# Two-layer trunk of two attentions, a state-space mixer and an MLP

A Trainium2 kernel in Tile, and a series of changes to it. Each change is traced through the code, then its result is given.

The kernel runs two layers over 544 tokens (512 prompt, 32 sample), held feature-major in "half" tiles and worked in two token halves of 272. Dense projections go through `unit`, which takes each operand as a high and a low F32R part and sums three products per block in a PSUM bank. The two attentions, the state-space scan and the gates are Python generators that `weave` steps by their progress and an estimate of TensorE time, so `weave` fixes the order in which the code writes its tiles. Cached key and value rows arrive by indirect DMA into the eight "kv" slots through `Cached`. Tile derives the semaphores from reads and writes, and each tag's slot count limits how many of its tiles are held at once.

## The inputs

The reference program's inputs, by name, type and shape:

~~~text
x_prompt: float32 [1, 512, 1024]
x_sample: float32 [8, 4, 1024]
cache_sb_k: float32 [2, 160, 128, 4, 64]
cache_sb_v: float32 [2, 160, 128, 4, 64]
cache_fox_k: float32 [2, 160, 128, 4, 64]
cache_fox_v: float32 [2, 160, 128, 4, 64]
cache_fox_logf: float32 [2, 160, 128, 4]
state_ssm: float32 [2, 8, 8, 64, 128]
state_conv: float32 [2, 8, 3, 1024]
page_table: int32 [8, 16]
norm1_g: float32 [2, 1024]
w_in: float32 [2, 1024, 6156]
b_forget: float32 [2, 4]
conv_w: float32 [2, 4, 1024]
conv_b: float32 [2, 1024]
dt_bias: float32 [2, 8]
a_log: float32 [2, 8]
d_skip: float32 [2, 8]
ssm_norm_g: float32 [2, 512]
w_sb_out: float32 [2, 256, 1024]
w_ssm_out: float32 [2, 512, 1024]
w_fox_out: float32 [2, 256, 1024]
w_o: float32 [2, 1024, 1024]
norm2_g: float32 [2, 1024]
w_up: float32 [2, 1024, 4096]
w_down: float32 [2, 4096, 1024]
final_norm_g: float32 [1024]
~~~

## The kernel

This version passes the check below. Parts that the changes do not touch are left out, as marked.

~~~python
from contextlib import ExitStack
import numpy as np
import concourse.bass as bass
import concourse.tile as tile
from concourse import mybir
F32 = mybir.dt.float32
F32R = mybir.dt.float32r
I32 = mybir.dt.int32
AF = mybir.ActivationFunctionType
OP = mybir.AluOpType
AX = mybir.AxisListType
PSUM = bass.MemoryType.PSUM
DRAM = bass.MemoryType.DRAM
P = 128
D = 1024
KD = D // P
DEPTH = 2
NP = 512
NB = 8
NQ = 4
NS = NB * NQ
T = NP + NS
TH = T // 2
PAST = 2048
PAGE = 128
NPG = PAST // PAGE
HD = 64
HALF = 4 * T
NEG = -1e30
EPS = 1e-6
COL_SB = 0
COL_FX = 768
COL_F = 1536
COL_Z = 1540
COL_XBC = 2052
COL_DT = 3076
COL_GATE = 3084
SLAB_SB, SLAB_FX, SLAB_SMALL, SLAB_Z, SLAB_XBC, SLAB_GATE = 0, 6, 12, 13, 17, 25
LR = NP + 3 + 7 * NB
LA = LR - 3
FFN = 4096
def _constants():
# ... lines 43 to 72 left out
    four = lambda m: np.tile(m, (4, 1))
# ... lines 74 to 83 left out
    add("rep", np.tile(np.eye(P).reshape(P, 4, 1, 32), (1, 1, 4, 1)).reshape(P, 512))
    add("ltri", same & (pg[:, None] < pg[None, :]))
    add("selh", np.arange(4)[:, None] == h[None, :])
    return np.ascontiguousarray(np.concatenate(parts, 1)), cols
def _slabs(w, kb, n):
    depth, rows, columns = w.shape
    w = w.reshape(depth, rows // (kb * P), kb, P, columns // n, n)
    return np.ascontiguousarray(w.transpose(0, 1, 4, 3, 2, 5).reshape(depth, -1, P, kb * n))
# ... lines 92 to 96 left out
NPC = _at
# ... lines 98 to 106 left out
def _layout(inputs):
    w = np.asarray(inputs["w_in"])
    cols = np.concatenate([np.arange(COL_SB, COL_F), np.arange(COL_F, COL_F + 32), np.arange(COL_DT, COL_DT + 96),
                           np.arange(COL_Z, COL_XBC), np.arange(COL_XBC, COL_DT), np.arange(COL_GATE, w.shape[2])])
    out = {"w_in": _slabs(w[:, :, cols], KD, P)}
    for name, kb, n in (("w_o", KD, P), ("w_up", KD, P), ("w_down", 4, 2 * P), ("w_ssm_out", 4, 2 * P),
                        ("w_sb_out", 2, 4 * P), ("w_fox_out", 2, 4 * P)):
        out[name] = _slabs(np.asarray(inputs[name]), kb, n)
    x = np.concatenate([np.asarray(inputs["x_prompt"]).reshape(NP, D), np.asarray(inputs["x_sample"]).reshape(NS, D)])
    out["x"] = np.ascontiguousarray(x.reshape(2, TH, 2, 4, P).transpose(0, 2, 4, 3, 1))
    h0 = np.asarray(inputs["state_ssm"])
    out["state_ssm"] = np.ascontiguousarray(h0.reshape(DEPTH, 4, 2, 512, P).transpose(0, 1, 4, 2, 3))
    c0 = np.asarray(inputs["state_conv"])
    out["state_conv"] = np.ascontiguousarray(c0.reshape(DEPTH, 24, 8, P).transpose(0, 3, 2, 1))
    out["params"] = _params(inputs)
    for name in ("cache_sb_k", "cache_fox_k"):
        k = np.asarray(inputs[name])
        k = k.reshape(*k.shape[:4], 2, 32)
        out[name] = np.ascontiguousarray(k.transpose(0, 1, 5, 3, 4, 2).reshape(-1, 1024))
    pt = np.asarray(inputs["page_table"])
    p = np.arange(P) // 32
    keys = pt.reshape(2, 4, NPG)[:, p].transpose(1, 2, 0).reshape(P, 2 * NPG)
    values = pt.reshape(NB, 4, 4)[:, :, p].transpose(2, 1, 0).reshape(P, 4 * NB)
    out["page_table"] = np.ascontiguousarray(np.concatenate([keys, values, pt.reshape(P, 1)], 1))
    return out
# ... lines 132 to 143 left out
def _trunk(ctx, tc, i, o, cc):
    nc = tc.nc
    act, dve, pool = nc.scalar, nc.vector, nc.gpsimd
    NPOOL = i["cache_sb_v"].shape[1]
    cst = ctx.enter_context(tc.tile_pool(name="cst", bufs=1))
    wp = ctx.enter_context(tc.tile_pool(name="wp", bufs=2))
    hp = ctx.enter_context(tc.tile_pool(name="hp", bufs=11))
    kvp = ctx.enter_context(tc.tile_pool(name="kvp", bufs=8))
    tr = ctx.enter_context(tc.tile_pool(name="tr", bufs=4))
    sm = ctx.enter_context(tc.tile_pool(name="sm", bufs=2))
    ps = ctx.enter_context(tc.tile_pool(name="ps", bufs=1, space=PSUM))
    dr = ctx.enter_context(tc.tile_pool(name="dr", bufs=2, space=DRAM))
    def half(dtype=F32):
        return hp.tile([P, HALF], dtype, tag="half", name="half")
    def blocks(t, n=4):
        return t[:, :n * T].rearrange("p (k t) -> p k t", t=T)
    class Feat:
        def __init__(self, n=KD, dtype=F32, now=True):
            self.n = n
            self.tiles = [blocks(half(dtype)) for _ in range(n // 4 if now else 0)]
        def at(self, k, t0, t1):
            return self.tiles[k // 4][:, k % 4, t0:t1]
    class View:
        def __init__(self, ap):
            self.ap, self.n = ap, ap.shape[1]
        def at(self, k, t0, t1):
            return self.ap[:, k, t0:t1]
    def kv(dtype=F32):
        return kvp.tile([P, 1024], dtype, tag="kv", name="kv")
    def trt():
        return tr.tile([P, 512], F32, tag="tr", name="tr", bufs=3)
    def tst():
        return tr.tile([P, 512], F32, tag="ts", name="ts", bufs=4)
    def gt():
        return tr.tile([P, TH], F32, tag="gt", name="gt", bufs=4)
    def rawt():
        return tr.tile([P, LR], F32, tag="raw", name="raw", bufs=5)
    BANKS = {"g": 2, "z": 2, "t": 1, "o": 1, "s": 1, "a": 1}
    def bank(tag):
        return ps.tile([P, 512], F32, tag=tag, name=tag, bufs=BANKS[tag])
    pe = {"t": 0.0}
    def mm(out, w, x, **kw):
        n = float(np.prod(x.shape[1:]))
        pe["t"] += n * (1 if x.dtype == F32R else 4) * out.shape[0] / P / 2400
        nc.tensor.matmul(out, w, x, **kw)
    def turned(out, x, one):
        pe["t"] += 0.1
        nc.tensor.transpose(out, x, one)
    def weave(*streams):
        live = [dict(g=g, n=n, a=a, b=b, done=0, at=0.0, cond=None) for g, n, a, b in streams]
        while live:
            held = [e for e in live if e["cond"] is None or e["cond"]()]
            ready = [e for e in held if e["at"] <= pe["t"]]
            if not ready:
                pe["t"] = min(e["at"] for e in held)
                continue
            s_ = min(ready, key=lambda e: e["a"] + (e["b"] - e["a"]) * e["done"] / e["n"])
            s_["done"] += 1
            try:
                r = next(s_["g"])
                s_["cond"] = r if callable(r) else None
                s_["at"] = 0.0 if callable(r) else pe["t"] + 0.3 * (r or 0.0)
            except StopIteration:
                live.remove(s_)
    def after(res, key):
        yield lambda: key in res
    def run(g):
        for _ in g:
            pass
    def some(g, n):
        for _ in range(n):
            yield next(g)
    def chain(*gs):
        for g in gs:
            yield from g
    act.preload_act_table_set("natural_log_exp_and_others")
    C = cst.tile([P, cc["reset"][0]], F32, name="C")
    x = Feat()
    nc.sync.dma_start(x.tiles[0][:, :, :TH], i["x"][0, 0])
    nc.scalar.dma_start(C[:, P:2 * P], i["consts"][:, P:2 * P])
    nc.sync.dma_start(x.tiles[1][:, :, :TH], i["x"][0, 1])
    PC = cst.tile([P, NPC + 6 * DEPTH], F32, name="PC")
    nc.scalar.dma_start(PC, i["params"])
    nc.gpsimd.dma_start(C[:, :P], i["consts"][:, :P])
    def cv(name, rows=P):
        a, b = cc[name]
        return C[:rows, a:b]
    ident, ones = cv("ident"), cv("ones")
    epsb = cst.tile([P, 1], F32, name="epsb")
    dve.memset(epsb, EPS)
    DSK = PC[:, NPC:NPC + 4 * DEPTH].rearrange("p (l k) -> p l k", l=DEPTH)
    FB = PC[:64, NPC + 4 * DEPTH:].rearrange("p (l n) -> p l n", l=DEPTH)
    sgnb = cst.tile([64, DEPTH], F32, name="sgnb")
    mulc = cst.tile([64, DEPTH], F32, name="mulc")
    idx = [cst.tile([P, 65], I32, name=f"idx{l}") for l in range(DEPTH)]
    def pc(name, l, k):
        c = PCOL[name, l] + k
        return PC[:, c:c + 1]
    def parameters():
        nc.sync.dma_start(C[:, 2 * P:], i["consts"][:, 2 * P:cc["reset"][0]])
        ptl = tr.tile([P, 65], I32, tag="ts", name="ptl", bufs=4)
        setup = trt()
        nc.gpsimd.dma_start(ptl, i["page_table"])
        pages = setup[:, 16:16 + 65]
        dve.tensor_copy(pages, ptl)
        for l in range(DEPTH):
            f = setup[:, 96 + 65 * l:96 + 65 * (l + 1)]
            dve.tensor_scalar(f[:, :64], pages[:, :64], float(l * NPOOL), 32.0, op0=OP.add, op1=OP.mult)
            dve.tensor_scalar(f[:, :64], f[:, :64], cv("rowbase"), None, op0=OP.add)
            dve.tensor_scalar(f[:, 64:], pages[:, 64:], float(l * NPOOL), None, op0=OP.add)
            dve.tensor_copy(idx[l], f)
        for l in range(DEPTH):
            dve.tensor_tensor(sgnb[:, l:l + 1], FB[:, l, 0:1], cv("fsgn", 64), op=OP.mult)
            act.activation(mulc[:, l:l + 1], FB[:, l, 1:2], AF.Exp)
            dve.tensor_scalar(mulc[:, l:l + 1], mulc[:, l:l + 1], -1.0, None, op0=OP.mult)
    krows = {c: i[c] for c in ("cache_sb_k", "cache_fox_k")}
    vrows = {c: i[c].rearrange("l n (s q) h d -> (l n s) (q h d)", q=4) for c in ("cache_sb_v", "cache_fox_v")}
    lrows = i["cache_fox_logf"].rearrange("l n s h -> (l n) (s h)")
    def gather(dst, rows, index):
        nc.gpsimd.indirect_dma_start(dst, None, rows, bass.IndirectOffsetOnAxis(ap=index, axis=0))
    def halves():
        return ((0, 0, TH), (1, TH, T))
    def split(hi, lo, src):
        act.copy(hi, src)
        dve.tensor_tensor(lo, src, hi.bitcast(F32), op=OP.subtract)
    def wsplit(raw, kb, n, keep=False):
        if keep:
            hi, lo = [kv(F32R).rearrange("p (k c) -> p k c", k=kb) for _ in range(2)]
        else:
            hi = wp.tile([P, kb, n], F32R, tag="wh", name="wh")
            lo = wp.tile([P, kb, n], F32R, tag="wl", name="wl")
# ... lines 275 to 277 left out
    def wslab(src, kb, n, keep=False):
        raw = wp.tile([P, kb, n], F32, tag="wr", name="wr", bufs=2)
        nc.sync.dma_start(raw, src.rearrange("p (k c) -> p k c", k=kb))
        return wsplit(raw, kb, n, keep)
    turn = {"n": 0, "tags": ("g",)}
    def unit(w, c0, x, s):
        hi, lo = w
        kb = hi.shape[1]
        t0, t1 = s * TH, (s + 1) * TH
        turn["n"] += 1
        acc = bank(turn["tags"][turn["n"] % len(turn["tags"])])[:, :TH]
        for k in range(kb):
            wh = hi[:, k, c0:c0 + P]
            mm(acc, wh, x[0].at(k, t0, t1), start=k == 0, stop=False)
            mm(acc, wh, x[1].at(k, t0, t1), start=False, stop=False)
        for k in range(kb):
            mm(acc, lo[:, k, c0:c0 + P], x[0].at(k, t0, t1), start=False, stop=k == kb - 1)
        return acc
    def soft(u, src):
        act.activation(u, src, AF.Abs)
        act.activation(u, u, AF.Exp, scale=-1.0)
        act.activation(u, u, AF.Ln, bias=1.0)
    def sigmoid(out, src):
        soft(out, src)
        dve.scalar_tensor_tensor(out, src, 0.0, out, op0=OP.min, op1=OP.subtract)
        act.activation(out, out, AF.Exp)
    def softplus(out, src):
        soft(out, src)
        dve.scalar_tensor_tensor(out, src, 0.0, out, op0=OP.max, op1=OP.add)
    def rsqrt(acc, scale):
        rb = gt()
        act.activation(rb, acc, AF.Ln, scale=scale, bias=epsb)
        act.activation(rb, rb, AF.Exp, scale=-0.5)
        return rb
    def rstd(ssq, scale, n, tag="g"):
        acc = bank(tag)[:, :n]
        mm(acc, ones, ssq)
        return rsqrt(acc, scale)
    def sumsq(ssq, x, k, s):
        src = x.at(k, s * TH, (s + 1) * TH)
        if k == 0:
            act.activation(ssq, src, AF.Square)
        else:
            q = tst()[:, :TH]
            act.activation(q, src, AF.Square)
            dve.tensor_tensor(ssq, ssq, q, op=OP.add)
    def scaled(h, x, gname, l, rb, s):
        t0, t1 = s * TH, (s + 1) * TH
        for k in range(KD):
            u = gt()
            dve.scalar_tensor_tensor(u, x.at(k, t0, t1), pc(gname, l, k), rb, op0=OP.mult, op1=OP.mult)
            split(h[0].at(k, t0, t1), h[1].at(k, t0, t1), u)
    def norm(h, x, gname, l, ssqs, s):
        scaled(h, x, gname, l, rstd(ssqs[s], 1.0 / D, TH, "t"), s)
    def ssq_tiles():
        t = sm.tile([P, T], F32, tag="ssq", name="ssq", bufs=1)
        return t[:, :TH], t[:, TH:], t
    h = Feat(dtype=F32R), Feat(dtype=F32R)
    idle = tr.tile([P, 512], F32R, tag="tr", name="idle", bufs=3)
    dve.memset(idle.bitcast(F32), 0.0)
    warm = bank("a")
    for n in 16 * (512,) + 4 * (TH,):
        mm(warm[:, :n], idle[:, :P], idle[:, :n])
    for s in range(2):
        acc = bank("t")[:, :TH]
        for k in range(KD):
            q = tst()[:, :TH]
            square = act.activation(q, x.at(k, s * TH, (s + 1) * TH), AF.Square)
            if s == 0 and k == 3:
                with tc.issue_after(square.ins):
                    for u in range(2):
                        nc.scalar.dma_start(x.tiles[u][:, :, TH:], i["x"][1, u])
            mm(acc, ones, q, start=k == 0, stop=k == KD - 1)
        scaled(h, x, "norm1_g", 0, rsqrt(acc, 1.0 / D), s)
    def qkv(res, l, col, h, ko, vo, vT, head):
        t = half()
        q = t[:, :2 * NP].rearrange("p (c t) -> p c t", t=NP)
        kT = t[:, 2 * NP:2 * NP + 2 * T].rearrange("p (c t) -> p c t", t=T)
        vn = tr.tile([P, 5, 256], F32, tag="vn", name="vn", bufs=2)
        qs = sm.tile([P, 2, NS], F32, tag="qs", name="qs")
        res.update(q=q, kT=kT, vn=vn, qs=qs)
        ws = []
        for m, s in [(m, s) for s in range(2) for m in range(head)] + [(m, s) for m in range(head, 6) for s in range(2)]:
            if s == 0:
                ws.append(wslab(i["w_in"][l, col + m], KD, P, 1 < m < head))
            c = m % 2
            for t0, t1 in ((s * TH, (s + 1) * TH),):
                a = unit(ws[m], 0, h, s)
                if m < 2:
                    act.mul(q[:, c, t0:min(t1, NP)], a[:, :min(t1, NP) - t0], 0.125)
                    if s:
                        act.mul(qs[:, c, :], a[:, NP - t0:], 0.125)
                elif m < 4:
                    act.copy(kT[:, c, t0:t1], a)
                else:
                    act.copy(vT[:, c, t0:t1], a)
                yield
        nc.sync.dma_start(o[ko][l], kT)
        for js in ((0, 1), (2, 3), (4,)):
            n = P if js[0] < 4 else NS
            b = bank("t")
            for m, j in enumerate(js):
                for c in range(2):
                    turned(b[:n, m * 256 + c * P:m * 256 + (c + 1) * P], vT[:, c, j * P:j * P + n], ident)
            dve.tensor_copy(vn[:n, js[0]:js[0] + len(js), :].rearrange("p j f -> p (j f)"), b[:n, :256 * len(js)])
            if js[0] < 4:
                yield
        nc.sync.dma_start(o["p_" + vo][l, 0].rearrange("(j p) h d -> p j (h d)", p=P), vn[:, :4, :])
        nc.sync.dma_start(o["s_" + vo][l].rearrange("b q h d -> (b q) (h d)"), vn[:NS, 4, :])
        res["whole"] = True
# ... lines 388 to 398 left out
    def fx_weights(w, z, n, cq, ck):
        dve.scalar_tensor_tensor(w[:, :n], z[:, :n], cq, ck[:, :n], op0=OP.add, op1=OP.subtract)
        diag(w[:, n - P:n], n - P, NEG, False)
        softmax(w[:, :n])
    def softmax(w):
        st = sm.tile([P, 2], F32, tag="st", name="st", bufs=4)
        dve.tensor_reduce(st[:, 0:1], w, axis=AX.X, op=OP.max, negate=True)
        act.activation(w, w, AF.Exp, bias=st[:, 0:1], accum_out=st[:, 1:2])
        dve.reciprocal(st[:, 1:2], st[:, 1:2])
        dve.tensor_scalar(w, w, st[:, 1:2], None, op0=OP.mult)
    def prompt_attention(r, y, weights):
        for c in range(2):
            wt = tr.tile([P, 2, 13 * P], F32, tag="pt", name="pt", bufs=1)
            for b in range(4):
                n = (b + 1) * P
                ws, zs = [], [bank("z") for _ in range(2)]
                for e in (1, 0):
                    hr = slice(64 * e, 64 * e + 64)
                    mm(zs[e][:, :n], r["q"][hr, c, b * P:(b + 1) * P], r["kT"][hr, c, :n])
                for e in range(2):
                    ws.append(trt())
                    weights(ws[e], zs[e], n, 2 * c + e, b)
                yield 12.0
                for e in range(2):
                    t = bank("t")
                    for k in range(b + 1):
                        turned(t[:, k * P:(k + 1) * P], ws[e][:, k * P:(k + 1) * P], ident)
                    to = wt[:, e, b * P:b * P + (3 * b + 1) * P].rearrange("p (k t) -> p k t", t=P)[:, ::3]
                    act.copy(to, t[:, :n].rearrange("p (k t) -> p k t", t=P))
                    yield 1.5
            acc = bank("o")
            for k in range(4):
                for e in (1, 0):
                    mm(acc[64 * e:64 * e + 64, k * P:], r["vn"][:, k, (2 * c + e) * 64:(2 * c + e) * 64 + 64],
                       wt[:, e, 4 * k * P:(3 * k + 4) * P], start=k == 0, stop=k == 3)
            act.copy(y[:, c, :NP], acc)
        r["prompt"] = True
    def sample_queries(qs):
        Q = sm.tile([P, 640], F32, tag="Q", name="Q", bufs=1)
        Qs = Q[:, :512].rearrange("p (c u r) -> p c u r", c=4, u=4)
        Qn = Q[:, 512:].rearrange("p (c r) -> p c r", c=4)
        pool.memset(Q, 0.0)
        rep = trt()
        nc.sync.dma_start(rep, i["consts"][:, cc["rep"][0]:cc["rep"][1]])
        b = bank("s")
        for c in range(2):
            for u in range(4):
                mm(b[:, (c * 4 + u) * NS:(c * 4 + u + 1) * NS],
                   rep[:, u * P:(u + 1) * P], qs[:, c, :])
        msk = cv("qsel").unsqueeze(1).unsqueeze(2).to_broadcast([P, 2, 4, 4])
        for c in range(2):
            for u in range(4):
                e = u // 2
                dve.tensor_tensor(
                    Qs[:, c::2, u, e * 16:e * 16 + 16].rearrange("p g (q a) -> p g q a", q=4),
                    b[:, (c * 4 + u) * NS:(c * 4 + u + 1) * NS].rearrange("p (g a q) -> p g q a", g=2, q=4),
                    msk, op=OP.mult)
            for e in range(2):
                r = slice(64 * e, 64 * e + 64)
                act.copy(Qn[r, c::2, e * 16:e * 16 + 16].rearrange("p g (q a) -> p g q a", q=4),
                         qs[r, c, :].rearrange("p (g a q) -> p g q a", g=2, q=4))
        return Qs, Qn
    class Cached:
        def __init__(self, jobs, depth):
            self.jobs, self.tiles, self.depth = list(jobs), [], depth
        def ahead(self, n=None):
            while self.jobs and len(self.tiles) < (self.depth if n is None else n):
                t = kv()
                gather(t, *self.jobs.pop(0))
                self.tiles.append(t)
# ... lines 469 to 472 left out
    def key_jobs(l, kc, c):
        return [(krows[kc], idx[l][:, n:n + 1]) for n in range(8 * c, 8 * c + 8)]
    def value_jobs(l, vc, c):
        return [(vrows[vc], idx[l][:, n:n + 1]) for n in range(32 + NB * c, 32 + NB * (c + 1))]
    def chunk_scores(rows, Qs):
        zb = bank("s")
        for pg in range(4):
# ... lines 480 to 487 left out
    def regrouped(col):
        b = bank("s")
        mm(b[:, :1], cv("regroup"), col)
        out = sm.tile([P, 1], F32, tag="regroup", name="regroup")
        dve.tensor_copy(out, b[:, :1])
        return out
    def chunk_values(rows, w, acc, first, last):
        wv = w.rearrange("p (n t) -> p t n", t=4)
        b = bank("s")
# ... lines 497 to 509 left out
    def new_scores(Qn, kT):
# ... lines 511 to 513 left out
        return zn[:, :NS]
    def new_values(w, vn, stop):
        b = bank("s")
        turned(b[:NS, :P], w, ident)
# ... lines 518 to 535 left out
    def sb_sample(l, r, y):
        k, v = "cache_sb_k", "cache_sb_v"
        jobs = key_jobs(l, k, 3)
        for c in (2, 1, 0):
            jobs += key_jobs(l, k, c) + value_jobs(l, v, c + 1)
        rows = Cached(jobs + value_jobs(l, v, 0), 6)
        rows.ahead()
        Qs, Qn = sample_queries(r["qs"])
        zn = sm.tile([P, NS], F32, tag="zn", name="zn", bufs=1)
        act.copy(zn, new_scores(Qn, r["kT"]))
        sn = sm.tile([P, NS], F32, tag="sn", name="sn", bufs=1)
        softplus(sn, zn)
        dve.tensor_tensor(sn, sn, cv("sb01"), op=OP.mult)
        dve.tensor_tensor_scan(sn[:, ::-1], sn[:, ::-1], sn[:, ::-1], 0.0, op0=OP.add, op1=OP.bypass)
        dve.tensor_tensor(zn, zn, sn, op=OP.subtract)
        dve.tensor_tensor(zn, zn, cv("sbneg"), op=OP.add)
        act.activation(zn, zn, AF.Exp)
        later = sm.tile([P, 1], F32, tag="later", name="later")
        dve.tensor_copy(later, sn[:, 0:1])
        w = acc = None
        for c in (3, 2, 1, 0):
            zb = yield from chunk_scores(rows, Qs)
            z, sc = tst(), tst()
            act.copy(z, zb)
            softplus(sc, z)
            dve.tensor_tensor_scan(sc[:, ::-1], sc[:, ::-1], sc[:, ::-1], later, op0=OP.add, op1=OP.bypass)
            later = sm.tile([P, 1], F32, tag="later", name="later")
            dve.tensor_copy(later, sc[:, 0:1])
            dve.tensor_tensor(z, z, sc, op=OP.subtract)
            act.activation(z, z, AF.Exp)
            yield
            if c == 3:
                yield lambda: "whole" in r
                acc = new_values(zn, r["vn"], False)
            else:
                yield from chunk_values(rows, w, acc, False, False)
            w = z
        yield 5.0
        yield from chunk_values(rows, w, acc, False, True)
        out = tst()
        dve.tensor_copy(out, acc)
        sample_output(out, y)
        r["sample"] = True
    def fx_sample(l, r, y, sq):
        k, v = "cache_fox_k", "cache_fox_v"
        jobs = key_jobs(l, k, 0)
        for c in (1, 2, 3):
            jobs += key_jobs(l, k, c) + value_jobs(l, v, c - 1)
        rows = Cached(jobs + value_jobs(l, v, 3), 6)
        rows.ahead()
        Qs, Qn = sample_queries(r["qs"])
        ckd, tt, selh = cache_cums(l)
        cn, cq = fox_sample_cums(sq["new"], tt, selh)
        zn = sm.tile([P, NS], F32, tag="zn", name="zn", bufs=1)
        dve.scalar_tensor_tensor(zn, new_scores(Qn, r["kT"]), cq, cn, op0=OP.add, op1=OP.subtract)
        dve.tensor_tensor(zn, zn, cv("fxneg"), op=OP.add)
        def column(tag):
            return sm.tile([P, 1], F32, tag=tag, name=tag)
        least, total = column("low"), column("total")
        dve.tensor_reduce(least, zn, axis=AX.X, op=OP.max, negate=True)
        act.activation(zn, zn, AF.Exp, bias=least, accum_out=total)
        out = tst()
# ... lines 598 to 632 left out
    def small_rows(res, l, h):
# ... lines 634 to 648 left out
        dram = dr.tile([40, T], F32, tag="rowsd", name="rowsd")
        nc.sync.dma_start(dram, rows[:40])
        tok = sm.tile([P, 5, 32], F32, tag="tok", name="tok", bufs=1)
# ... lines 652 to 659 left out
        new = sm.tile([4, NS], F32, tag="new", name="new")
        dve.tensor_copy(new, rows[:4, NP:])
        res.update(new=new, rowsd=dram, tok=tok)
    def cache_cums(l):
        tri = tst()[:, :2 * P]
        nc.sync.dma_start(tri, i["consts"][:, cc["ltri"][0]:cc["selh"][1]])
        lg = kv()[:, :512]
        gather(lg, lrows, idx[l][:, 64:65])
        lv = lg.rearrange("p (s h) -> p h s", h=4)
        cu = kv()[:, :512]
        c3 = cu.rearrange("p (h s) -> p h s", h=4)
        for h in range(4):
            dve.tensor_tensor_scan(c3[:, h, :], lv[:, h, :], lv[:, h, :], 0.0, op0=OP.add, op1=OP.bypass)
        tot = sm.tile([P, 8], F32, tag="tot", name="tot")
        dve.tensor_copy(tot[:, 0:4], c3[:, :, P - 1])
        b = bank("s")
        mm(b[:, 0:4], tri[:, :P], tot[:, 0:4])
        dve.tensor_copy(tot[:, 4:8], b[:, 0:4])
        for h in range(4):
            dve.tensor_scalar(c3[:, h, :], c3[:, h, :], tot[:, 4 + h:5 + h], None, op0=OP.add)
        dram = dr.tile([NB, 4, NPG, P], F32, tag="ckd", name="ckd")
        for h in range(4):
            nc.sync.dma_start(dram[:, h], c3[:, h, :])
        bt = bank("s")
        mm(bt[:4, :NB], tot[:, 0:4], cv("bones"))
        tt = sm.tile([4, NB], F32, tag="tt", name="tt")
        dve.tensor_copy(tt, bt[:4, :NB])
        return dram, tt, tri[:32, P:]
    def fox_sample_cums(new, tt, selh):
        cs = sm.tile([32, NS], F32, tag="cs", name="cs", bufs=1)
# ... lines 690 to 695 left out
        cn = sm.tile([P, NS + 1], F32, tag="cn", name="cn", bufs=1)
        dve.tensor_copy(cn[:, :NS], b[:, :NS])
        tmp = sm.tile([P, NS], F32, tag="ctmp", name="ctmp", bufs=1)
# ... lines 699 to 701 left out
    def conv_state(l):
        cs = rawt()[:, :KD * 51].rearrange("p (k n) -> p k n", n=51)
        with nc.allow_non_contiguous_dma(reason="three values per batch and feature"):
            nc.sync.dma_start(cs[:, :, :24], i["state_conv"][l])
        return cs
    def samp(ap, off):
        return ap[:, off:off + 7 * NB].rearrange("p (b n) -> p b n", n=7)
# ... lines 709 to 744 left out
    def gate_unit(w, h, s, out):
        c = gt()
        act.copy(c, unit(w, 0, h, s))
        sigmoid(out, c)
        return c
    def zgate(res, l, h):
        yield lambda: "ssd" in res
        y = res["y"]
        for m in range(4):
            w = wslab(i["w_in"][l, SLAB_Z + m], KD, P)
            for s, t0, t1 in halves():
# ... lines 756 to 759 left out
                yield
        res["gate"] = True
    def chunk_turned(out, x, j):
        if j < 4:
            turned(out, x[:, j * P:(j + 1) * P], ident)
        else:
            for p0 in range(0, P, NS):
                mm(out[p0:p0 + NS], x[:, NP:], ident)
    def heads(t, n):
        return t.rearrange("p (h l) -> p h l", l=n)
    def token_layout(xf, tok, j, te):
        x0, x1 = xf.tiles
        b = bank("z")
        for k in range(4):
            chunk_turned(b[:, k * P:(k + 1) * P], x0[:, k], j)
        xd = rawt()[:, :512]
        dtb = tok[:, j, 24:32].unsqueeze(2).to_broadcast([P, 8, 64])
        dve.tensor_tensor(xd.rearrange("p (h d) -> p h d", d=64), b.rearrange("p (h d) -> p h d", d=64),
                          dtb, op=OP.mult)
        b2 = bank("t")
        for k in range(2):
            chunk_turned(b2[:, k * P:(k + 1) * P], x1[:, k], j)
        bt = rawt()[:, :256]
        act.copy(bt, b2[:, :256])
        xe = rawt()[:, :512]
        pool.tensor_tensor(xe.rearrange("p (h d) -> p h d", d=64), xd.rearrange("p (h d) -> p h d", d=64),
                           te.unsqueeze(2).to_broadcast([P, 8, 64]), op=OP.mult)
        return xd, xe, bt
# ... lines 788 to 795 left out
    def ssd_prompt(l, sq):
# ... lines 797 to 801 left out
        for c in range(4):
# ... lines 803 to 808 left out
            te = sm.tile([P, 16], F32, tag="te", name="te")
# ... lines 810 to 813 left out
            act.activation(seg, seg, AF.Exp)
            act.activation(ab, ab, AF.Exp)
            dve.tensor_copy(te[:, 8:16], ab[:, :, P - 1])
            yield
            xd, xe, bt = token_layout(sq["xa"], tok, c, te[:, 0:8])
            yield
            b = bank("z")
            for g in range(2):
                mm(b[:, g * P:(g + 1) * P], x1[:, g, t0:t0 + P], x1[:, 2 + g, t0:t0 + P])
            for g in range(2):
                hs = slice(4 * g, 4 * g + 4)
                dve.tensor_tensor(seg[:, hs], seg[:, hs],
                                  b[:, g * P:(g + 1) * P].unsqueeze(1).to_broadcast([P, 4, P]), op=OP.mult)
# ... lines 827 to 831 left out
            for k in range(4):
                for e in range(2):
                    h = 2 * k + e
                    d = acc[64 * e:64 * e + 64, k * P:(k + 1) * P]
                    mm(d, xd[:, h * 64:(h + 1) * 64], seg[:, h, :], start=True, stop=c == 0)
                    if c:
                        mm(d, st[:, h * 64:(h + 1) * 64], ab[:, h, :], start=False, stop=True)
            for k in range(4):
                dve.scalar_tensor_tensor(y[:, k, t0:t0 + P], x0[:, k, t0:t0 + P], DSK[:, l, k:k + 1],
                                         acc[:, k * P:(k + 1) * P], op0=OP.mult, op1=OP.add)
            b = bank("z")
            for g in range(2):
                mm(b[:, g * 256:(g + 1) * 256], bt[:, g * P:(g + 1) * P], xe[:, g * 256:(g + 1) * 256])
            ns = rawt()[:, :512]
            if c == 0:
                dve.tensor_copy(ns, b)
            else:
                dve.tensor_tensor(ns.rearrange("p (h d) -> p h d", d=64), st.rearrange("p (h d) -> p h d", d=64),
                                  te[:, 8:16].unsqueeze(2).to_broadcast([P, 8, 64]), op=OP.mult)
                dve.tensor_tensor(ns, ns, b, op=OP.add)
            st = ns
            yield
        nc.sync.dma_start(o["p_state"][l], st)
        yield
    def ssd_sample(l, sq):
# ... lines 857 to 863 left out
        A = rawt()
# ... lines 865 to 869 left out
        te = sm.tile([P, 16], F32, tag="te", name="te")
        pk = heads(gt()[:, :256], NS)
        dve.tensor_tensor(pk, seg, cv("last").unsqueeze(1).to_broadcast([P, 8, NS]), op=OP.mult)
        dve.tensor_reduce(te[:, 0:8], pk, axis=AX.X, op=OP.add)
        act.activation(te[:, 0:8], te[:, 0:8], AF.Exp)
        dve.tensor_tensor(seg, seg, cv("smneg").unsqueeze(1).to_broadcast([P, 8, NS]), op=OP.add)
        act.activation(seg, seg, AF.Exp)
        act.activation(ab, ab, AF.Exp)
        xd, xe, bt = token_layout(sq["xa"], tok, 4, te[:, 0:8])
        b = bank("z")
        for g in range(2):
            mm(b[:NS, g * NS:(g + 1) * NS], x1[:, g, NP:], x1[:, 2 + g, NP:])
        for g in range(2):
            hs = slice(4 * g, 4 * g + 4)
            dve.tensor_tensor(seg[:NS, hs], seg[:NS, hs],
                              b[:NS, g * NS:(g + 1) * NS].unsqueeze(1).to_broadcast([NS, 4, NS]), op=OP.mult)
        yd = bank("o")[:, :4 * NS].rearrange("p (k t) -> p k t", t=NS)
        for k in range(4):
            for e in range(2):
                h = 2 * k + e
                mm(yd[64 * e:64 * e + 64, k, :], xd[:NS, h * 64:(h + 1) * 64], seg[:NS, h, :])
        ts = sm.tile([P, 4, NS], F32, tag="tsum", name="tsum", bufs=1)
        act.copy(ts, yd)
        xe, bt = parted(xe, "xpart"), parted(bt, "bpart")
        ys = sm.tile([P, 256], F32, tag="ysum", name="ysum", bufs=1)
        yield
        for bh in range(4):
# ... lines 897 to 905 left out
            if bh == 0:
                dve.tensor_scalar(ys, yo, own, None, op0=OP.mult)
            else:
                dve.scalar_tensor_tensor(ys, yo, own, ys, op0=OP.mult, op1=OP.add)
            bms = rawt()[:, :512].bitcast(F32R).rearrange("p (g n) -> p g n", g=2)
            for g in range(2):
                dve.tensor_tensor(bms[:, g].rearrange("p (b n) -> p b n", n=P),
                                  bt[:, g * P:(g + 1) * P].bitcast(F32).unsqueeze(1).to_broadcast([P, 2, P]),
                                  cv("bmask")[:, bh * 2:bh * 2 + 2].unsqueeze(2).to_broadcast([P, 2, P]),
                                  op=OP.mult)
            for bb in range(2):
                b = bank("z")
                for g in range(2):
                    mm(b[:, g * 256:(g + 1) * 256], bms[:, g, bb * P:(bb + 1) * P], xe[:, g * 256:(g + 1) * 256])
                hv = h0v[:, bb].rearrange("p (h d) -> p h d", d=64)
                last = ab[:, :, (bh * 2 + bb) * NQ + NQ - 1]
                dve.tensor_tensor(hv, hv, last.unsqueeze(2).to_broadcast([P, 8, 64]), op=OP.mult)
                dve.tensor_tensor(h0v[:, bb], h0v[:, bb], b, op=OP.add)
                yield 1.5
            nc.sync.dma_start(o["s_state"][l, bh], h0v)
            yield
        yo = bank("o")[:, :4 * NS].rearrange("p (k t) -> p k t", t=NS)
# ... lines 928 to 955 left out
    def gate_slab(l, br, m):
        return wslab(i["w_in"][l, SLAB_GATE + br * KD + m], KD, P)
    def first_gates(l, br, h, mixed, ms):
        for m in ms:
# ... lines 960 to 962 left out
            for s, t0, t1 in halves():
                gate_unit(w, h, s, mixed.at(m, t0, t1))
                yield
    def first_branch(l, wname, kb, y, mixed, wait):
        yield from wait
        y = y()
# ... lines 969 to 976 left out
    def mix(l, br, wname, kb, y, h, mixed, wait=(), out=None, gates=None):
        per = 8 // kb
        def project(m, s, sg):
            t0, t1 = s * TH, (s + 1) * TH
            b = unit(w["b"], (m % per) * P, y, s)
            dve.tensor_tensor(sg, sg, b, op=OP.mult)
            if out is None:
                dve.tensor_tensor(mixed.at(m, t0, t1), mixed.at(m, t0, t1), sg, op=OP.add)
            else:
                dve.tensor_tensor(sg, mixed.at(m, t0, t1), sg, op=OP.add)
                split(out[0].at(m, t0, t1), out[1].at(m, t0, t1), sg)
        w, todo = {}, []
        for m, s in [(m, s) for m in range(KD) for s in range(2)]:
            if gates and m < gates.n:
                sg = gates.at(m, s * TH, (s + 1) * TH)
            else:
                if s == 0:
                    w["g"] = gate_slab(l, br, m)
                sg = gt()
                gate_unit(w["g"], h, s, sg)
            if m == 0 and s == 1:
                yield from wait
                y = y()
            if todo:
                project(*todo.pop())
            if s == 0 and m % 4 == 0:
                for f in out or ():
                    f.tiles.append(blocks(half(F32R)))
            if s == 0 and m % per == 0:
                w["b"] = wslab(i[wname][l, m // per], kb, per * P)
            todo.append((m, s, sg))
            yield
        project(*todo.pop())
    def branch(y, c0):
        t = half(F32R)[:, :4 * T].rearrange("p (k t) -> p k t", t=T)
        out = View(t[:, 0:2]), View(t[:, 2:4])
        for k in range(2):
            split(out[0].at(k, 0, T), out[1].at(k, 0, T), y[:, c0 + k, :])
        return out
    def mlp(l, h, x, ssqs, ready):
        for f in range(8):
            u = Feat(4, F32R), Feat(4, F32R)
            def up(w, m, s):
                t0, t1 = s * TH, (s + 1) * TH
                a = unit(w, 0, h, s)
                r = gt()
                act.activation(r, a, AF.Relu)
                act.activation(r, r, AF.Square)
                split(u[0].at(m, t0, t1), u[1].at(m, t0, t1), r)
            def down(w, m, s):
                t0, t1 = s * TH, (s + 1) * TH
                b = unit(w, (m % 2) * P, u, s)
                dve.tensor_tensor(x.at(m, t0, t1), x.at(m, t0, t1), b, op=OP.add)
                if f == 7:
                    sumsq(ssqs[s], x, m, s)
            for ms in ((0, 1, 2), (3,)) if f == 0 else ((0, 1), (2, 3)):
                w = [wslab(i["w_up"][l, 4 * f + m], KD, P, n > 1)
                     for n, m in enumerate(ms)]
                for s in range(2):
                    for n, m in enumerate(ms):
                        up(w[n], m, s)
            w = {}
            def slab(m):
                w[m // 2] = wslab(i["w_down"][l, 4 * f + m // 2], 4, 2 * P, f == 7)
            if f < 7:
                for m in range(KD):
                    if m % 2 == 0:
                        slab(m)
                    for s in range(2):
                        down(w[m // 2], m, s)
            else:
                for s in range(2):
                    for m in range(KD):
                        if s == 0 and m % 2 == 0:
                            slab(m)
                        down(w[m // 2], m, s)
                        if s == 1 and m == 1:
                            ready(0)
        ready(1)
    for l in range(DEPTH):
        if l:
            xd = dr.tile([2, P, 4, T], F32, tag="xd", name="xd")
            for u in range(2):
                nc.sync.dma_start(xd[u], x.tiles[u])
        sb, fx, sq = {}, {}, {}
        y = blocks(half())
        gsb = qkv(sb, l, SLAB_SB, h, "sb_k", "sb_v", y[:, 0:2], 3)
        gfx = qkv(fx, l, SLAB_FX, h, "fox_k", "fox_v", y[:, 2:4], 2)
        if l:
            turn["tags"] = ("g",)
        run(some(gsb, 3))
        if not l:
            parameters()
        run(some(gsb, 1))
        run(some(gsb, 4))
        cs = conv_state(l)
        ssb = sb_sample(l, sb, y[:, 0:2])
        ckp = {}
        def fxw(w, z, n, hd, b):
            if hd % 2 == 0 and b == 0:
                ckp["t"] = kv().rearrange("p (h t) -> p h t", h=2)
                nc.sync.dma_start(ckp["t"], sq["rowsd"][hd:hd + 2, :NP].partition_broadcast(P))
            fx_weights(w, z, n, sq["tok"][:, b, hd:hd + 1], ckp["t"][:, hd % 2, :])
        sfx = fx_sample(l, fx, y[:, 2:4], sq)
        mixed, fg = Feat(now=False), Feat(4, now=False)
        main = chain(gsb, small_rows(sq, l, h), xbc(sq, l, h, cs), gfx, first_gates(l, 1, h, mixed, range(5)),
                     zgate(sq, l, h), first_gates(l, 1, h, mixed, range(5, KD)),
                     first_branch(l, "w_ssm_out", 4, lambda: sq["out"], mixed, after(sq, "out")),
                     mix(l, 0, "w_sb_out", 2, lambda: branch(y, 0), h, mixed,
# ... lines 1086 to 1127 left out
        if l + 1 < DEPTH:
            hn = Feat(now=False), Feat(now=False)
            def ready(s):
                if s == 0:
                    for u in range(2):
# ... lines 1133 to 1136 left out
            continue
        def ready(s):
            t0, t1 = s * TH, (s + 1) * TH
            rb = rstd(ssqs[s], 1.0 / D, TH, "t")
# ... lines 1141 to 1152 left out
_INS = ["x", "cache_sb_k", "cache_sb_v", "cache_fox_k", "cache_fox_v", "cache_fox_logf", "state_ssm", "state_conv",
        "page_table", "w_in", "w_sb_out", "w_ssm_out", "w_fox_out", "w_o", "w_up", "w_down", "params"]
_OUTS = [("y", (2, 2, P, 4, TH)), ("sb_k", (DEPTH, P, 2, T)), ("fox_k", (DEPTH, P, 2, T)),
         ("p_state", (DEPTH, P, 512)), ("s_state", (DEPTH, 4, P, 2, 512)), ("conv", (DEPTH, P, 8, 27))]
for _g, _b, _t in (("p_", 1, NP), ("s_", NB, NQ)):
    _OUTS += [(_g + "sb_v", (DEPTH, _b, _t, 4, HD)), (_g + "fox_v", (DEPTH, _b, _t, 4, HD)),
              (_g + "fox_logf", (DEPTH, _b, _t, 4))]
_RETURNED = ["y_prompt", "y_sample"] + [_g + n for _g in ("p_", "s_") for n in (
    "sb_k", "sb_v", "fox_k", "fox_v", "fox_logf", "ssm", "conv")]
def kernel(**inputs):
    import concourse.bacc as _bacc
    from concourse.bass_utils import run_bass_kernel_spmd as _run
    nc = _bacc.Bacc("TRN2", target_bir_lowering=False, num_devices=1, dynamic_dma_scratch_size=8192)
    consts, cc = _constants()
    arrays, ins, outs = {}, {}, {}
    laid = _layout(inputs)
    for name in _INS + ["consts"]:
        a = consts if name == "consts" else laid[name] if name in laid else np.ascontiguousarray(inputs[name])
        arrays[f"in_{name}_dram"] = a
        ins[name] = nc.dram_tensor(f"in_{name}_dram", a.shape, mybir.dt.from_np(a.dtype), kind="ExternalInput").ap()
    for n, (name, shape) in enumerate(_OUTS):
        outs[name] = nc.dram_tensor(f"out_{n}_dram", shape, F32, kind="ExternalOutput").ap()
    with tile.TileContext(nc, schedule_with_timeline_sim=True) as tc:
        with ExitStack() as ctx:
            _trunk(ctx, tc, ins, outs, cc)
    r = _run(nc, [arrays], core_ids=[0])
    return _restore({name: np.asarray(r.results[0][f"out_{n}_dram"]) for n, (name, _) in enumerate(_OUTS)})
~~~

## The check

Each version is built for the chip and then run in the instruction-level simulator with its race detector on. The run must end, and the outputs must be finite and agree with the reference within bounds. A version can fail by a data race (a PSUM bank conflict among them), a semaphore race, a deadlock, NaN or inf, wrong values, a read of memory that it has not written, or a refusal by the build. The simulator fills memory that was never written with NaN and refuses most reads of bytes that still belong to an earlier tile. Tile gives a tile its slot at its first write; tiles of one tag take their slots in the order in which the code first writes them, while other ready work may be reordered; a deadlock over slots is found when the kernel is built.

## Change 1, to the kernel above

This one passes the check and is taken as given; a later change starts from it.

~~~diff
--- before.py
+++ after.py
@@ -333,11 +333,11 @@
         t = sm.tile([P, T], F32, tag="ssq", name="ssq", bufs=1)
         return t[:, :TH], t[:, TH:], t
     h = Feat(dtype=F32R), Feat(dtype=F32R)
-    idle = tr.tile([P, 512], F32R, tag="tr", name="idle", bufs=3)
-    dve.memset(idle.bitcast(F32), 0.0)
+    idle = trt()
+    dve.memset(idle, 0.0)
     warm = bank("a")
-    for n in 16 * (512,) + 4 * (TH,):
-        mm(warm[:, :n], idle[:, :P], idle[:, :n])
+    for _ in range(5):
+        mm(warm, idle[:, :P], idle)
     for s in range(2):
         acc = bank("t")[:, :TH]
         for k in range(KD):
~~~

## Change 2, to the kernel above

~~~diff
--- before.py
+++ after.py
@@ -202,7 +202,7 @@
             try:
                 r = next(s_["g"])
                 s_["cond"] = r if callable(r) else None
-                s_["at"] = 0.0 if callable(r) else pe["t"] + 0.3 * (r or 0.0)
+                s_["at"] = 0.0 if callable(r) else pe["t"] + 1.0 * (r or 0.0)
             except StopIteration:
                 live.remove(s_)
     def after(res, key):
@@ -581,7 +581,7 @@
         jobs = key_jobs(l, k, 0)
         for c in (1, 2, 3):
             jobs += key_jobs(l, k, c) + value_jobs(l, v, c - 1)
-        rows = Cached(jobs + value_jobs(l, v, 3), 6)
+        rows = Cached(jobs + value_jobs(l, v, 3), 7)
         rows.ahead()
         Qs, Qn = sample_queries(r["qs"])
         ckd, tt, selh = cache_cums(l)
~~~

The change raises the delay factor in weave from 0.3 to 1.0 and the depth of the Cached rows in fx_sample from 6 to 7. Two things are to be checked: whether the eight "kv" slots cover the rows gathered by rows.ahead() plus lg and cu in cache_cums until a row is released, and whether weave's new interleaving lets every tag's tiles obtain slots in code order.

`rows.ahead()` calls `kv()` and `gather` until `len(self.tiles)` reaches `self.depth`, now 7, and the job list starts with eight key jobs. The gathers need only `idx[l]`, so seven rows take seven of the eight "kv" slots. `cache_cums` then gathers `lg` into the eighth. `cu` is the ninth: its first write is the scan into `c3[:, h, :]`, which also reads `lg`, so `lg` cannot leave before `cu` has a slot.

A slot must therefore come from a row. The rows are consumed by `chunk_scores` and `chunk_values`, called after `cache_cums` and working into `bank("s")`, a tag with one slot. Ahead of those tiles stands the `b` of `cache_cums`, written by `mm(b[:, 0:4], tri[:, :P], tot[:, 0:4])`. `tot` is copied from `c3`, hence from `cu`. So `cu` waits for a row, the row for a later "s" tile, that tile for `b`, and `b` for `cu`.

The factor 1.0 in `weave` changes order only at a yield. None stands between `rows.ahead()` and the scan, so the circle closes under any interleaving.

Verdict: it deadlocks.

Result: the version deadlocked.

~~~text
DeadlockException: Deadlock detected!
Tile cs_15978 (needed by I-15979, InstMemset from kernel.py::690) is waiting for a slot of tag 'cs' (without tag= or offset=, a tile's tag is its name) of pool 'sm' (bufs=1); all of that tag's slots are held by cs_4325.
Tile Q_12237 (needed by I-12238, InstMemset from kernel.py::440) is waiting for a slot of tag 'Q' (without tag= or offset=, a tile's tag is its name) of pool 'sm' (bufs=1); all of that tag's slots are held by Q_4271.
Tile wh_5257 (needed by I-5259, InstTensorCopy from kernel.py::275) is waiting for a slot of tag 'wh' (without tag= or offset=, a tile's tag is its name) of pool 'wp' (bufs=2); all of that tag's slots are held by wh_4937, wh_5143.
[cut]
~~~

## Change 3, on top of change 1

~~~diff
--- before.py
+++ after.py
@@ -342,11 +342,7 @@
         acc = bank("t")[:, :TH]
         for k in range(KD):
             q = tst()[:, :TH]
-            square = act.activation(q, x.at(k, s * TH, (s + 1) * TH), AF.Square)
-            if s == 0 and k == 3:
-                with tc.issue_after(square.ins):
-                    for u in range(2):
-                        nc.scalar.dma_start(x.tiles[u][:, :, TH:], i["x"][1, u])
+            act.activation(q, x.at(k, s * TH, (s + 1) * TH), AF.Square)
             mm(acc, ones, q, start=k == 0, stop=k == KD - 1)
         scaled(h, x, "norm1_g", 0, rsqrt(acc, 1.0 / D), s)
     def qkv(res, l, col, h, ko, vo, vT, head):
~~~

The change removes the tc.issue_after block whose two nc.scalar.dma_start calls copy i["x"][1, u] into x.tiles[u][:, :, TH:]. Two things are to be checked: whether a remaining instruction writes x.tiles[u][:, :, TH:] before the Square activations read it at s == 1, and whether scaled and the later residual path read loaded values of x for tokens from TH on.

`x = Feat()` makes two "half" tiles, each viewed as four feature blocks of `T` = 544 tokens. The writes left before the loop are `nc.sync.dma_start(x.tiles[0][:, :, :TH], i["x"][0, 0])` and its twin for `x.tiles[1]`. They cover tokens 0 to 271 of every block. The deleted pair carried `i["x"][1, u]` and was the only load of tokens 272 to 543 into these tiles.

At `s == 0` the Squares read `x.at(k, 0, 272)`, which is loaded. At `s == 1`, `k == 0`, the activation reads `x.at(0, 272, 544)`. No earlier instruction writes those bytes, so Tile has no producer to make it wait for, and the read meets memory that was never written.

`scaled` at `s == 1` reads the same range in all eight blocks. `scaled` needs `rsqrt(acc, 1.0 / D)`, which is built from these Squares, so the Square meets the gap first. On a chip the fault is real as well: 272 tokens would be computed from stale SBUF contents.

Verdict: it reads memory that it has not written, or goes out of bounds.

Result: the version read memory that it had not written, or went out of bounds.

~~~text
RuntimeError: Attempt to read data for sbuf tensor half_80 (id: 7) accessed memory that's uninitialized
~~~

## Change 4, to the kernel above

This one passes the check and is taken as given; later changes start from it.

~~~diff
--- before.py
+++ after.py
@@ -163,6 +163,11 @@
             self.tiles = [blocks(half(dtype)) for _ in range(n // 4 if now else 0)]
         def at(self, k, t0, t1):
             return self.tiles[k // 4][:, k % 4, t0:t1]
+    class Tokens:
+        def __init__(self):
+            self.tiles = [half()[:, :4 * T].rearrange("p (s k t) -> p s k t", s=2, t=TH) for _ in range(2)]
+        def at(self, k, t0, t1):
+            return self.tiles[k // 4][:, t0 // TH, k % 4]
     class View:
         def __init__(self, ap):
             self.ap, self.n = ap, ap.shape[1]
@@ -218,10 +223,10 @@
             yield from g
     act.preload_act_table_set("natural_log_exp_and_others")
     C = cst.tile([P, cc["reset"][0]], F32, name="C")
-    x = Feat()
-    nc.sync.dma_start(x.tiles[0][:, :, :TH], i["x"][0, 0])
+    x = Tokens()
+    nc.sync.dma_start(x.tiles[0][:, 0], i["x"][0, 0])
+    nc.scalar.dma_start(x.tiles[1][:, 0], i["x"][0, 1])
     nc.scalar.dma_start(C[:, P:2 * P], i["consts"][:, P:2 * P])
-    nc.sync.dma_start(x.tiles[1][:, :, :TH], i["x"][0, 1])
     PC = cst.tile([P, NPC + 6 * DEPTH], F32, name="PC")
     nc.scalar.dma_start(PC, i["params"])
     nc.gpsimd.dma_start(C[:, :P], i["consts"][:, :P])
@@ -343,10 +348,12 @@
         for k in range(KD):
             q = tst()[:, :TH]
             square = act.activation(q, x.at(k, s * TH, (s + 1) * TH), AF.Square)
+            if s == 0:
+                squared = square.ins
             if s == 0 and k == 3:
                 with tc.issue_after(square.ins):
                     for u in range(2):
-                        nc.scalar.dma_start(x.tiles[u][:, :, TH:], i["x"][1, u])
+                        nc.scalar.dma_start(x.tiles[u][:, 1], i["x"][1, u])
             mm(acc, ones, q, start=k == 0, stop=k == KD - 1)
         scaled(h, x, "norm1_g", 0, rsqrt(acc, 1.0 / D), s)
     def qkv(res, l, col, h, ko, vo, vT, head):
@@ -842,7 +849,7 @@
             b = bank("z")
             for g in range(2):
                 mm(b[:, g * 256:(g + 1) * 256], bt[:, g * P:(g + 1) * P], xe[:, g * 256:(g + 1) * 256])
-            ns = rawt()[:, :512]
+            ns = (rawt() if c < 3 else sm.tile([P, T], F32, tag="ssq", name="pst", bufs=1))[:, :512]
             if c == 0:
                 dve.tensor_copy(ns, b)
             else:
@@ -986,7 +993,9 @@
                 dve.tensor_tensor(sg, mixed.at(m, t0, t1), sg, op=OP.add)
                 split(out[0].at(m, t0, t1), out[1].at(m, t0, t1), sg)
         w, todo = {}, []
-        for m, s in [(m, s) for m in range(KD) for s in range(2)]:
+        n = gates.n if gates else 0
+        order = [(m, s) for s in range(2) for m in range(n)] + [(m, s) for m in range(n, KD) for s in range(2)]
+        for m, s in order:
             if gates and m < gates.n:
                 sg = gates.at(m, s * TH, (s + 1) * TH)
             else:
@@ -994,7 +1003,7 @@
                     w["g"] = gate_slab(l, br, m)
                 sg = gt()
                 gate_unit(w["g"], h, s, sg)
-            if m == 0 and s == 1:
+            if (m, s) == order[1]:
                 yield from wait
                 y = y()
             if todo:
@@ -1010,8 +1019,9 @@
     def branch(y, c0):
         t = half(F32R)[:, :4 * T].rearrange("p (k t) -> p k t", t=T)
         out = View(t[:, 0:2]), View(t[:, 2:4])
-        for k in range(2):
-            split(out[0].at(k, 0, T), out[1].at(k, 0, T), y[:, c0 + k, :])
+        for _, t0, t1 in halves():
+            for k in range(2):
+                split(out[0].at(k, t0, t1), out[1].at(k, t0, t1), y[:, c0 + k, t0:t1])
         return out
     def mlp(l, h, x, ssqs, ready):
         for f in range(8):
@@ -1064,11 +1074,14 @@
         gfx = qkv(fx, l, SLAB_FX, h, "fox_k", "fox_v", y[:, 2:4], 2)
         if l:
             turn["tags"] = ("g",)
-        run(some(gsb, 3))
-        if not l:
+        if l:
+            run(some(gsb, 8))
+        else:
+            with tc.issue_after(squared):
+                run(some(gsb, 3))
+            run(some(gsb, 3))
             parameters()
-        run(some(gsb, 1))
-        run(some(gsb, 4))
+            run(some(gsb, 2))
         cs = conv_state(l)
         ssb = sb_sample(l, sb, y[:, 0:2])
         ckp = {}
~~~

## Change 5, on top of change 4

~~~diff
--- before.py
+++ after.py
@@ -776,7 +776,7 @@
         return t.rearrange("p (h l) -> p h l", l=n)
     def token_layout(xf, tok, j, te):
         x0, x1 = xf.tiles
-        b = bank("z")
+        b = bank("g")
         for k in range(4):
             chunk_turned(b[:, k * P:(k + 1) * P], x0[:, k], j)
         xd = rawt()[:, :512]
@@ -824,7 +824,7 @@
             yield
             xd, xe, bt = token_layout(sq["xa"], tok, c, te[:, 0:8])
             yield
-            b = bank("z")
+            b = bank("g")
             for g in range(2):
                 mm(b[:, g * P:(g + 1) * P], x1[:, g, t0:t0 + P], x1[:, 2 + g, t0:t0 + P])
             for g in range(2):
@@ -846,7 +846,7 @@
             for k in range(4):
                 dve.scalar_tensor_tensor(y[:, k, t0:t0 + P], x0[:, k, t0:t0 + P], DSK[:, l, k:k + 1],
                                          acc[:, k * P:(k + 1) * P], op0=OP.mult, op1=OP.add)
-            b = bank("z")
+            b = bank("g")
             for g in range(2):
                 mm(b[:, g * 256:(g + 1) * 256], bt[:, g * P:(g + 1) * P], xe[:, g * 256:(g + 1) * 256])
             ns = (rawt() if c < 3 else sm.tile([P, T], F32, tag="ssq", name="pst", bufs=1))[:, :512]
@@ -883,7 +883,7 @@
         act.activation(seg, seg, AF.Exp)
         act.activation(ab, ab, AF.Exp)
         xd, xe, bt = token_layout(sq["xa"], tok, 4, te[:, 0:8])
-        b = bank("z")
+        b = bank("g")
         for g in range(2):
             mm(b[:NS, g * NS:(g + 1) * NS], x1[:, g, NP:], x1[:, 2 + g, NP:])
         for g in range(2):
@@ -921,7 +921,7 @@
                                   cv("bmask")[:, bh * 2:bh * 2 + 2].unsqueeze(2).to_broadcast([P, 2, P]),
                                   op=OP.mult)
             for bb in range(2):
-                b = bank("z")
+                b = bank("g")
                 for g in range(2):
                     mm(b[:, g * 256:(g + 1) * 256], bms[:, g, bb * P:(bb + 1) * P], xe[:, g * 256:(g + 1) * 256])
                 hv = h0v[:, bb].rearrange("p (h d) -> p h d", d=64)
~~~

The change moves five PSUM allocations in token_layout, ssd_prompt and ssd_sample from tag "z" to tag "g", which unit also uses. Two things are to be checked: whether the two "g" slots serve these tiles and unit's accumulators in first-write order under weave, and whether the reads that release each b can finish, rawt() slots included, without needing a later "g" tile.

The printed callers of `unit` read its accumulator in the step that wrote it: `act.copy(c, unit(w, 0, h, s))` in `gate_unit`, `dve.tensor_tensor(sg, sg, b, op=OP.mult)` in `mix`, and the `act.mul` and `act.copy` calls before the yield in `qkv`. The five moved `b` tiles are also written and read between two yields: into `xd`, into `seg` twice, into `ns`, and into `h0v[:, bb]`. `weave` switches streams only at a yield. When one of these "g" tiles is first written, the earlier ones have had all their readers traced, so two slots suffice.

`mm` and `turned` advance `pe["t"]` by amounts that do not depend on the tag, and no yield moves, so the code order of every other tag stays that of the version it starts from. `seg` and `h0v` are updated in place. `xd` and `ns` need "raw" slots: at `ns` the tiles of `ssd_prompt` are `st`, `xd`, `bt`, `xe` and `ns`, five for five slots, and at `c == 3` `ns` uses "ssq". `bt` and `xe` are last read by the matmuls into this same `b`. No printed release needs a later "g" tile.

Verdict: it passes the check.

Result: the version passed the check.
